# A change to a kernel

A Trainium2 kernel in raw Bass. Each change is traced through the code before it is run; then its result is given, and at the end why.

## The inputs

From the reference program:

~~~python
D_MODEL = 1024
BATCH = 1
SEQ = 512
DEPTH = 2
DEC_BATCH = 8
DEC_SEQ = 4
PAST_LEN = 512
PAGE_SIZE = 128
F32 = jnp.float32
D_SSM = D_MODEL // 2
D_ATTN = D_MODEL - D_SSM
SSM_GROUP = 16
N_SSM_GROUPS = D_SSM // SSM_GROUP
SSM_STATE = 64
HEAD_DIM = 64
N_HEADS = D_ATTN // HEAD_DIM
N_KV_HEADS = 2
N_REP = N_HEADS // N_KV_HEADS
N_IDX_HEADS = 8
IDX_DIM = 64
IDX_SCALE = (IDX_DIM ** -0.5) * (N_IDX_HEADS ** -0.5)
TOPK_MAX = 256
Q_BLOCK = 128
N_BUCKETS = 32
MAX_DISTANCE = 128
D_FF = 2816
N_EXPERTS = 8
TOP_K_EXPERTS = 2
D_FF_EXPERT = 1408
N_DENSE = (DEPTH + 1) // 2
N_MOE = DEPTH // 2
D_PLE = 256
LN_EPS = 1e-5
ALPHA = (2 * DEPTH) ** 0.25
BETA = (8 * DEPTH) ** -0.25
IN_SPLITS = (D_SSM, N_HEADS * HEAD_DIM, N_KV_HEADS * HEAD_DIM, N_KV_HEADS * HEAD_DIM,
             N_IDX_HEADS * IDX_DIM, IDX_DIM, N_IDX_HEADS)
D_IN = sum(IN_SPLITS)
kernel_name = 's5_dsa_hymba_deepnorm_step'
~~~

The reference program's inputs, by name, type and shape:

~~~text
x_prompt: float32 [1, 512, 1024]
x_sample: float32 [8, 4, 1024]
p_prompt: float32 [2, 1, 512, 256]
p_sample: float32 [2, 8, 4, 256]
cache_k: float32 [2, 40, 128, 2, 64]
cache_v: float32 [2, 40, 128, 2, 64]
cache_kidx: float32 [2, 40, 128, 64]
state_ssm_re: float32 [2, 8, 32, 64]
state_ssm_im: float32 [2, 8, 32, 64]
page_table: int32 [8, 4]
ln_emb_g: float32 [1024]
ln_emb_b: float32 [1024]
w_in: float32 [2, 1024, 1864]
ssm_a_re: float32 [2, 32, 64]
ssm_a_im: float32 [2, 32, 64]
ssm_log_dt: float32 [2, 32]
ssm_b_re: float32 [2, 32, 64, 16]
ssm_b_im: float32 [2, 32, 64, 16]
ssm_c_re: float32 [2, 32, 16, 64]
ssm_c_im: float32 [2, 32, 16, 64]
ssm_d: float32 [2, 512]
ssm_w_glu: float32 [2, 512, 1024]
rel_bias: float32 [32, 8]
w_out: float32 [2, 1024, 1024]
ln1_g: float32 [2, 1024]
ln1_b: float32 [2, 1024]
ffn_w_gate: float32 [1, 1024, 2816]
ffn_w_up: float32 [1, 1024, 2816]
ffn_w_down: float32 [1, 2816, 1024]
moe_w_router: float32 [1, 1024, 8]
moe_b_router: float32 [1, 8]
moe_w_gate: float32 [1, 8, 1024, 1408]
moe_w_up: float32 [1, 8, 1024, 1408]
moe_w_down: float32 [1, 8, 1408, 1024]
ple_w_gate: float32 [2, 1024, 1024]
ple_w_proj: float32 [2, 256, 1024]
ln2_g: float32 [2, 1024]
ln2_b: float32 [2, 1024]
~~~

## The kernel

This version passes the check below. Parts that the changes do not touch are left out, as marked.

~~~python
import math
import concourse.bass as bass
from concourse import mybir
from contextlib import ExitStack
DM, SEQ, L, NB, DT, PAST, PAGE = 1024, 512, 2, 8, 4, 512, 128
NS = NB * DT
T = SEQ + NS
KC = DM // 128
CH = 8
NC = SEQ // CH
G, GC, SN = 32, 16, 64
HG = G // 2
HP = HG // 2
CW = NB + NC
NH, HD = 8, 64
NQT = SEQ // 128
TOPK_P = min(256, SEQ // 4)
TOPK_S = min(256, (PAST + DT) // 4)
NPG = PAST // PAGE
NPOOL = NB * NPG + (NB * NPG + 3) // 4
FE, NE = 1408, 8
FT = FE // 128
ALPHA = (2 * L) ** 0.25
LN_EPS = 1e-5
IDX_SCALE = (64 ** -0.5) * (8 ** -0.5)
NEG = -1e30
GONE = -3.0e38
RING = 6
SLOT = FT * 128
BLOCK_JOBS = 2 * FT + KC
WIN_T = 15
PAR_F = 3 + 4 * GC + 2 * NB
BW = SEQ + 128
C_ID, C_CM, C_MC, C_EX, C_MW, C_OH, C_MS, C_TK, C_MT, C_OF = 0, 128, 256, 384, 640, 704, 832, 864, 1408, 1536
C_TI = C_OF + BW
C_E1, C_EC = C_TI + 5, C_TI + 13
C_END = C_TI + 21
CAP = 176
ORD = 1024
TT = 5
XROWS = (NE + 1) * CAP
def build(nc, io):
    fp32, i32 = mybir.dt.float32, mybir.dt.int32
    ALU, ACT, AX = mybir.AluOpType, mybir.ActivationFunctionType, mybir.AxisListType
    ctx = ExitStack()
    with ctx:
        def sb(name, shape, dt=fp32):
            return ctx.enter_context(nc.sbuf_tensor(name, shape, dt))
        def sem(name):
            return ctx.enter_context(nc.semaphore(name))
# ... lines 51 to 71 left out
        mkp = sb("mark_pool", [128, 1])
        m8x = sb("mark", [128, 1])
        ph = sb("phase", [128, 18340])
        idx = sb("idx", [128, 4 * TT], i32)
# ... lines 76 to 80 left out
            def __init__(self, t, at=0):
                self.t, self.at = t, at
            def __call__(self, n, rows=128, lo=0):
                self.at += n
                return self.t[lo:lo + rows, self.at - n:self.at]
        cut = Cut(ph)
        U = cut(G * CW).rearrange("p (g c) -> p g c", g=G)
        U2 = cut(G * NB).rearrange("p (g b) -> p g b", g=G)
# ... lines 89 to 93 left out
        BT = cut(2 * HP * 128).rearrange("p (k e n) -> p k e n", k=2, e=HP)
        CP = [cut(HP * (CH + 1) * GC).rearrange("p (e m c) -> p e m c", e=HP, c=GC) for _ in range(2)]
        BP = [cut(HP * CH * GC).rearrange("p (e m c) -> p e m c", e=HP, c=GC) for _ in range(2)]
        Bb = [cut(HP * GC).rearrange("p (e c) -> p e c", e=HP) for _ in range(2)]
        E = [cut(HP * NC).rearrange("p (e c) -> p e c", e=HP) for _ in range(2)]
        GM = [cut(HP * NC).rearrange("p (e c) -> p e c", e=HP) for _ in range(2)]
        GS = [cut(HP * NC).rearrange("p (e c) -> p e c", e=HP) for _ in range(2)]
        HW_ = NB + NC + 1
        H = [cut(HP * HW_).rearrange("p (e c) -> p e c", e=HP) for _ in range(2)]
        R8 = cut(HP * NC).rearrange("p (e c) -> p e c", e=HP)
        Y = cut(HG * CW).rearrange("p (g c) -> p g c", g=HG)
        hout = cut(2 * HP * (NB + 1)).rearrange("p (k e b) -> p k e b", k=2, e=HP)
        P = [cut((CH + 1) * HP).rearrange("p (m e) -> p m e", e=HP) for _ in range(2)]
# ... lines 107 to 109 left out
        T1 = cf[:, 2048:2048 + 1152]
        T2 = cf[:, 3200:3200 + 1152]
# ... lines 112 to 121 left out
        PT = cut(2 * NQT * 512).rearrange("p (g k c) -> p g k c", g=2, k=NQT)
# ... lines 123 to 133 left out
        SK = PAST + NS
# ... lines 135 to 168 left out
        gt = [xtok, ph[:, gt1_at:gt1_at + TT * DM].rearrange("p (t d) -> p t d", t=TT)]
# ... lines 170 to 173 left out
        NXZ = (XROWS + 127) // 128
        pair = [ctx.enter_context(nc.psum_tensor(f"pair{i}", [128, 1024], fp32)) for i in range(4)]
        def bank(i):
            return pair[i // 2][:, 512 * (i % 2):512 * (i % 2) + 512]
        def even(i):
            return pair[i][:, :].rearrange("p (h c) -> p h c", h=2)[:, :, 0:T // 2]
        udram = nc.dram_tensor("u_scratch", (4 * 128, T), fp32, kind="Internal")
        ydram = nc.dram_tensor("y_scratch", (4 * 128, T), fp32, kind="Internal")
        fdram = nc.dram_tensor("f_scratch", (NH, 128, BW), fp32, kind="Internal")
        xs = nc.dram_tensor("gathered_x", (XROWS + 2 * TT * 128, DM), fp32, kind="Internal")
        ys = nc.dram_tensor("gathered_y", (NE * CAP, DM), fp32, kind="Internal")
# ... lines 185 to 202 left out
        g_mm, h_ready, y_mm, y_ready = sem("g_mm"), sem("h_ready"), sem("y_mm"), sem("y_ready")
# ... lines 204 to 217 left out
        pt_in, r_mm, gts_ready, gb_mm, gb_ready = sem("p_in"), sem("r_mm"), sem("gts_ready"), sem("gb_mm"), sem("gb_ready")
        ple_used = sem("ple_used")
        gdiff, gexp = sem("gate_diff"), sem("gate_exp")
        hid_ready = sem("hid_ready")
        zero_set, xs_zero = sem("zero_set"), sem("xs_zero")
        xt_mm, xt_ready, sel_ready, rank_mm = sem("xt_mm"), sem("xt_ready"), sem("sel_ready"), sem("rank_mm")
        one_set, idx_ready, scattered, ov_ready = sem("one_set"), sem("idx_ready"), sem("scattered"), sem("ov_ready")
        flag_mm, flag_ready = sem("flag_mm"), sem("flag_ready")
        xg_in, silu_ready, y_free, ys_out = sem("xg_in"), sem("silu_ready"), sem("y_free"), sem("ys_out")
        gt_in = [sem(f"gt_in{tt}") for tt in range(TT)]
        gt_scaled, comb_ready = sem("gt_scaled"), sem("comb_ready")
        last_filled = [sem("last_filled0"), sem("last_filled1")]
        last_emptied = [sem("last_emptied0"), sem("last_emptied1")]
        stored, y_stored = sem("stored"), sem("y_stored")
        class Count:
            def __init__(self):
                self.n = [0] * 4
            def take(self, s):
                self.n[s] += 1
                return self.n[s]
        def experts(l):
            return 2 if l == 0 else NE
        def first_block(l):
            return 0 if l == 0 else 2
        LAYER_JOBS = WIN_T + 8 + 8 + 8
        JOBS = [0, LAYER_JOBS + BLOCK_JOBS * experts(0)]
        FFN_USES = [8, 8, 7, 7]
        def ffn_plan():
            seen = [0] * 4
            steps = [("up", f, (0, 1) if f % 2 == 0 else (2, 3)) for f in range(FT)]
            steps += [("down", m, ((2 + m) % 4,)) for m in range(KC)]
            for kind, i, ps in steps:
                yield kind, i, [(s, seen[s]) for s in ps]
                for s in ps:
                    seen[s] += 1
        def moe_plan():
            seen = [0] * 4
            steps = [("up", f, f % 4) for f in range(FT)] + [("down", i, (3, 0, 1, 2)[i]) for i in range(4)]
            steps += [("xg", 0, 3), ("xg", 1, 0), ("yg", 0, 1), ("yg", 1, 2)]
            for kind, i, s in steps:
                yield kind, i, s, seen[s]
                seen[s] += 1
        MOE_USES = [5, 5, 5, 4]
        C_ROWS = (128, CAP - 128)
        def banks(s, n):
            return pair[s][:, :].rearrange("p (h c) -> p h c", h=2)[:, :, 0:n]
        def uses_before(l, s):
            n = int(s < 2)
            for k in range(l):
                n += 12 + 2 * int(s < 2) + FFN_USES[s] * experts(k)
            return n
        def halves(t):
            return t.rearrange("p (h c) -> p h c", h=2)
        def bc(t, axis, n):
            t = t.unsqueeze(axis)
            shape = list(t.shape)
            shape[axis] = n
            return t.to_broadcast(shape)
        block = ctx.enter_context(nc.Block())
        @block.sync
        def _(sp):
            for kc in range(KC):
                sp.dma_start(x[:, kc, :], io["x_t"][:, kc, :]).then_inc(x_in[kc], 16)
            sp.dma_start(lnp[:, :, :], io["ln_p"]).then_inc(ln_in, 16)
            def load(n, cols, src):
                if n >= RING:
                    sp.wait_ge(jobs_begun, n - RING + 2)
                sp.dma_start(ring[:, n % RING, 0:cols], src).then_inc(w_loaded[n % RING], 16)
            for l in range(L):
                n = JOBS[l]
                for m in range(WIN_T - 1):
                    load(n + m, 1024, io["w_in_t"][l, m])
                load(n + WIN_T - 1, KC * 136, io["w_v_t"][l])
                n += WIN_T
                for m in range(8):
                    load(n + m, 512, io["w_glu_t"][l, m])
                for m in range(8):
                    load(n + 8 + m, 1024, io["w_out_t"][l, m])
                for m in range(8):
                    load(n + 16 + m, 1280, io["w_ple_t"][l, m])
                n += 24
                def blocks(n, first, count):
                    with sp.Fori(0, count) as e:
                        blk = e + first
                        for k in range(BLOCK_JOBS):
                            sp.wait_ge(jobs_begun, e * BLOCK_JOBS + (n + k - RING + 2))
                            if k < 2 * FT:
                                src, cols = io["w_gu_t"][bass.ds(blk, 1), k, :, :], 1024
                            else:
                                src, cols = io["w_dn_t"][bass.ds(blk, 1), k - 2 * FT, :, :], SLOT
                            sp.dma_start(ring[:, (n + k) % RING, 0:cols],
                                         src.rearrange("o p c -> p (o c)")).then_inc(w_loaded[(n + k) % RING], 16)
                blocks(n, first_block(l), experts(l))
                if l == 1:
                    sp.wait_ge(flag_ready, 1)
                    left = sp.value_load(flag[0:1, 0:1], min_val=0, max_val=2 * T)
                    with sp.If(left > 0):
                        blocks(n + BLOCK_JOBS * NE, first_block(l), NE)
            for kc in range(KC):
                sp.wait_ge(x_ready, KC * 2 * L + kc + 1)
                sp.dma_start(io["o_y"][:, kc, :], x[:, kc, :]).then_inc(y_stored, 16)
            sp.wait_ge(y_stored, 16 * KC)
        @block.gpsimd
        def _(pool):
# ... lines 322 to 334 left out
            for l in range(L):
# ... lines 336 to 345 left out
                for r in range(CH):
                    j = CH - 1 - r
                    rows = slice(GC * r, GC * r + GC)
                    pool.dma_start(U[rows, :, NB:CW], uv[:, :, NC * j:NC * j + NC]).then_inc(u_in, 16)
                    if j < DT:
                        pool.dma_start(U[rows, :, 0:NB], uv[:, :, SEQ + NB * j:SEQ + NB * j + NB]).then_inc(u_in, 16)
                    else:
                        jj = j - DT
                        pool.dma_start(U2[rows, :, :], uv[:, :, SEQ + NB * jj:SEQ + NB * jj + NB]).then_inc(u_in, 16)
                nc.gpsimd.memset(toep[:, :, :], 0.0).then_inc(toep_zero, 1)
                for hf in range(2):
                    v = 2 * l + hf
# ... lines 358 to 364 left out
                    if hf == 0:
                        pool.dma_start(ph[:, par_at:par_at + HP * PAR_F], io["ssm_t"][l, 1]).then_inc(par_in, 16)
                    pool.dma_start(io["o_h"][l, hf], hout[:, :, :, :].rearrange("p k e b -> p (k e b)")).then_inc(stored, 16)
                    pool.wait_ge(y_ready, v + 1)
                    if hf == 0:
                        nc.gpsimd.memset(toep[:, :, :], 0.0).then_inc(toep_zero, 1)
                    yv = ydram.ap().rearrange("(g h) c -> h g c", h=GC)[:, HG * hf:HG * hf + HG, :]
                    for t in range(CH):
                        rows = slice(GC * t, GC * t + GC)
                        pool.dma_start(yv[:, :, NC * t:NC * t + NC], Y[rows, :, NB:CW]).then_inc(y_out, 16)
                        if t < DT:
                            pool.dma_start(yv[:, :, SEQ + NB * t:SEQ + NB * t + NB], Y[rows, :, 0:NB]).then_inc(y_out, 16)
                pool.wait_ge(y_out, 16 * 12 * 2 * (l + 1))
                pool.dma_start(cat[:, 0:4, :], ydram.ap().rearrange("(k p) c -> p k c", p=128)).then_inc(y_in, 16)
                def load_pages(r, kinds, done):
                    with pool.Fori(0, 16) as i:
                        pg = pool.value_load(ptab[0:1, bass.ds(i + 16 * r, 1)], min_val=0, max_val=NPOOL - 1)
                        for dst, src in kinds:
                            pool.dma_start(dst[:, bass.ds(i, 1), :],
                                           src[l, bass.ds(pg, 1), :, :].rearrange("o p c -> p o c")).then_inc(done, 16)
                load_pages(0, ((pgs[0][2], io["c_i"]),), pages_in[0])
                load_pages(0, ((pgs[0][0], io["c_k"]), (pgs[0][1], io["c_v"])), pages_kv[0])
# ... lines 387 to 397 left out
                if l == 0:
                    nc.gpsimd.memset(zt, 0.0).then_inc(zero_set, 1)
                    pool.wait_ge(zero_set, 1)
                    for i in range(NXZ):
                        rows = min(128, XROWS - 128 * i)
                        pool.dma_start(xs.ap()[128 * i:128 * i + rows, :], zt[0:rows, :]).then_inc(xs_zero, 16)
            nc.gpsimd.memset(one[:, :], 1.0).then_inc(one_set, 1)
            pool.wait_ge(xt_ready, TT)
            pool.wait_ge(idx_ready, 1)
# ... lines 407 to 410 left out
                                            xtok[0:rows, tt, :], None).then_inc(scattered, 16)
            pool.wait_ge(scattered, 16 * 2 * TT)
            def load_rows(e):
                src = xs.ap()[0:XROWS, :].rearrange("(e c) d -> e c d", c=CAP)[bass.ds(e, 1), :, :]
                pool.dma_start(xgt[:, 0, :], src[:, 0:128, :].rearrange("o c d -> c (o d)")).then_inc(xg_in, 16)
                pool.dma_start(xgt[0:C_ROWS[1], 1, :], src[:, 128:CAP, :].rearrange("o c d -> c (o d)")).then_inc(xg_in, 16)
            load_rows(0)
            nc.gpsimd.memset(mkp[:, 0:1], 0.0).then_inc(y_free, 1)
            base = [uses_before(1, s) + 12 + int(s < 2) + int(s in (0, 3)) for s in range(4)]
            with pool.Fori(0, NE) as e:
                pool.wait_ge(filled[0], e * MOE_USES[0] + base[0])
                load_rows(e + 1)
                for s in (1, 2):
                    pool.wait_ge(emptied[s], e * MOE_USES[s] + (base[s] + MOE_USES[s]))
                dst = ys.ap().rearrange("(e c) d -> e c d", c=CAP)[bass.ds(e, 1), :, :]
                pool.dma_start(dst[:, 0:128, :].rearrange("o c d -> c (o d)"), ygt[:, 0, :]).then_inc(ys_out, 16)
                pool.dma_start(dst[:, 128:CAP, :].rearrange("o c d -> c (o d)"), ygt[0:C_ROWS[1], 1, :]).then_inc(ys_out, 16)
                pool.wait_ge(ys_out, e * 32 + 32)
                nc.gpsimd.memset(mkp[:, 0:1], 0.0).then_inc(y_free, 1)
            for tt in range(TT):
                rows = 128 if tt < 4 else NS
                for k in range(2):
                    col = 2 * TT + 2 * tt + k
                    pool.indirect_dma_start(gt[k][0:rows, tt, :], None, ys.ap(),
                                            bass.IndirectOffsetOnAxis(ap=idx[0:rows, col:col + 1].bitcast(mybir.dt.uint32), axis=0)).then_inc(gt_in[tt], 16)
            pool.wait_ge(stored, 16 * 6 * L)
        @block.tensor
        def _(pe):
            mm = nc.tensor.matmul
            c = Count()
            def begin(s):
                n = c.take(s)
                if n > 1:
                    pe.wait_ge(emptied[s], n - 1)
                return n
            def all_empty():
                for s in range(4):
                    if c.n[s]:
                        pe.wait_ge(emptied[s], c.n[s])
            def product(s, w, kcs, rhs, split, rows=128, note=None, norm=None):
                for half, (a, b) in enumerate(((0, split), (split, T))):
                    for i, kc in enumerate(kcs):
                        if norm is not None and half == 0:
                            pe.wait_ge(x_ready, KC * norm + kc + 1)
                        last = mm(pair[s][0:rows, 512 * half:512 * half + b - a], w(kc), rhs(kc)[:, a:b],
                                  start=(i == 0), stop=(i == len(kcs) - 1))
                        if note is not None and half == 0 and i == 0:
                            last.then_inc(note, 1)
                last.then_inc(filled[s], 1)
            def job(n, s, cols, kcs, rhs, split=T // 2, norm=None):
                begin(s)
                pe.wait_ge(w_loaded[n % RING], 16 * (n // RING + 1))
                product(s, lambda kc: ring[:, n % RING, cols * kc:cols * kc + 128], kcs, rhs, split, note=jobs_begun, norm=norm)
            def layer_norm(k):
                end = k == 2 * L
                def total(s, t, tiles, ready, done):
                    for kc in tiles:
                        ready(kc)
                        for h in range(2):
                            o = pair[s][:, 512 * h:512 * h + T // 2]
                            last = mm(o, ones[:, :], t(kc)[:, T // 2 * h:T // 2 * h + T // 2],
                                      start=(kc == tiles[0]), stop=(kc == tiles[-1]))
                    last.then_inc(done, 1)
# ... lines 474 to 490 left out
            for h in range(NH):
# ... lines 492 to 494 left out
                mm(p[:, 0:512], relb[0:32, h, :], cst[0:32, C_OF:C_OF + 512], start=True, stop=True)
                mm(p[:, 512:512 + 128], relb[0:32, h, :], cst[0:32, C_OF + 512:C_OF + BW], start=True, stop=True).then_inc(f_mm, 1)
            pe.wait_ge(tk_ready, 1)
            pe.wait_ge(f_ready, NH)
            mm(pair[2][:, 0:512], reltk, cst[:, C_TK:C_TK + 512], start=True, stop=True)
            mm(pair[2][:, 512:512 + NS], reltk, cst[:, C_TK + 512:C_TK + SK], start=True, stop=True).then_inc(bs_mm, 1)
            for l in range(L):
                n = JOBS[l]
# ... lines 503 to 519 left out
                for hf in range(2):
# ... lines 521 to 535 left out
                        e, lo = g // 2, 64 * (g % 2)
                        o = pair[2 + g % 2][0:GC, 128 * e:128 * e + 128]
                        for k in range(2):
                            last = mm(o, Bb[k][lo:lo + 64, e], CP[k][lo:lo + 64, e, 0:CH].rearrange("p m c -> p (m c)"),
                                      start=(k == 0), stop=(k == 1))
                    last.then_inc(kd_mm, 1)
                    pe.wait_ge(bt_ready, v)
                    pe.wait_ge(u_in, 256 * (l + 1))
                    pe.wait_ge(u_zero, l + 1)
                    for k in range(2):
                        for gl in range(HG):
                            e, lo, g = gl // 2, 64 * (gl % 2), HG * hf + gl
                            mm(bank(k)[lo:lo + 64, NC * e:NC * e + NC], BT[:, k, e, lo:lo + 64], U[:, g, NB:CW],
                               start=True, stop=True)
                            last = mm(bank(2)[lo:lo + 64, 64 * k + NB * e:64 * k + NB * e + NB], BT[0:64, k, e, lo:lo + 64],
                                      U2[0:64, g, :], start=True, stop=True)
                    last.then_inc(g_mm, 1)
                    pe.wait_ge(h_ready, v)
                    pe.wait_ge(toep_in, 128 * v)
                    for gl in range(HG):
                        e, lo, g = gl // 2, 64 * (gl % 2), HG * hf + gl
                        o = bank(4 + 2 * (gl % 2) + e // 6)[:, CW * (e % 6):CW * (e % 6) + CW]
                        mm(o, toep[:, HP * (gl % 2) + e, :], U[:, g, :], start=True, stop=False)
                        for k in range(2):
                            last = mm(o, CP[k][lo:lo + 64, e, 1:CH + 1].rearrange("p m c -> p (m c)"),
                                      H[k][lo:lo + 64, e, 0:CW], start=False, stop=(k == 1))
                    last.then_inc(y_mm, 1)
                pe.wait_ge(y_ready, 2 * l + 2)
                pe.wait_ge(hout_ready, 2 * l + 2)
                ni, nl, npt = 8 * 3 * l, 8 * NQT * l, 20 * l
                for b in range(NQT):
                    w = 128 * (b + 1)
                    qs = slice(128 * b, 128 * b + 128)
                    for h in range(NH):
# ... lines 570 to 576 left out
                        hide = nosel[:, 0:w] if b else cst[:, C_CM:C_CM + 128]
                        mm(o, negid, hide, start=False, stop=True).then_inc(lg_mm, 1)
                        nl += 1
                    if b + 1 < NQT:
                        for h in range(NH):
# ... lines 582 to 584 left out
                            mm(bank(ni % 2)[:, 0:w + 128], qi[lo:lo + 64, h // 2, 128 * b + 128:128 * b + 256], kin[lo:lo + 64, 0:w + 128],
                               start=True, stop=True).then_inc(idx_mm, 1)
                            ni += 1
                    else:
                        pe.wait_ge(lg_used, nl)
                        pe.wait_ge(relu_ready, ni)
                        mm(bank(4)[:, 0:NS], cst[0:NH, C_OH:C_OH + 128], wn[0:NH, SEQ:T], start=True, stop=True).then_inc(wr_mm, 1)
                        pe.wait_ge(qz_ready, l + 1)
                        for r in range(2):
# ... lines 594 to 596 left out
                            for bi in range(4):
                                mm(bank(0)[32 * bi:32 * bi + 32, :], lz[:, 32 * bi:32 * bi + 32],
                                   pgI[:, 4 * bi:4 * bi + 4, :], start=True, stop=True)
                            mm(bank(1)[:, 0:NS], lz, kin[:, SEQ:T], start=True, stop=True).then_inc(si_mm, 1)
                            if r == 0:
                                pe.wait_ge(wr_ready, l + 1)
# ... lines 603 to 722 left out
                    def rows_in(i):
                        s = (3, 0)[i]
                        for q_ in range(4):
                            kc = 4 * i + q_
                            o = pair[s][:, 512 * (q_ // 2) + CAP * (q_ % 2):][:, 0:CAP]
                            for ct, rows in enumerate(C_ROWS):
                                last = nc.tensor.transpose(o[:, 128 * ct:128 * ct + rows], xgt[0:rows, ct, 128 * kc:128 * kc + 128],
                                                           cst[0:rows, C_ID:C_ID + rows])
                        last.then_inc(filled[s], 1)
# ... lines 732 to 737 left out
                        def held(s, seen):
                            pe.wait_ge(emptied[s], e * MOE_USES[s] + (c0[s] + seen))
                        def tile_in(k):
                            nn = n + k
                            pe.wait_ge(w_loaded[nn % RING], e * (16 * BLOCK_JOBS // RING) + 16 * (nn // RING + 1))
                            return ring[:, nn % RING, :]
# ... lines 744 to 800 left out
        def _(act):
            A = nc.scalar.activation
            steps = [0]
            c = Count()
            def link(ins):
                steps[0] += 1
                ins.then_inc(act_step, 1)
                act.wait_ge(act_step, steps[0])
            def got(s):
                act.wait_ge(filled[s], c.take(s))
# ... lines 811 to 834 left out
            def step_exp(v):
                act.wait_ge(par_in, 16 * v)
                A(sm[:, 0, :], par[:, 2, :], ACT.Exp).then_inc(ldt, 1)
            def radius(v):
                act.wait_ge(theta, 2 * v - 1)
                A(sm[:, 3, :], sm[:, 1, :], ACT.Exp)
                A(sm[:, 4, :], sm[:, 1, :], ACT.Exp, scale=float(CH)).then_inc(expd, 1)
            def angle(v):
                act.wait_ge(theta, 2 * v)
                A(sm[:, 5:7, :], sm[:, 7:9, :], ACT.Sin).then_inc(sincos, 1)
            for l in range(L):
# ... lines 846 to 893 left out
                def sample_relu(r):
                    act.wait_ge(si_mm, 2 * l + r + 1)
                    if r:
                        act.wait_ge(sc_mm, 2 * l + 1)
                    A(rls[:, 0:PAST], bank(0), ACT.Relu)
                    A(rls[:, PAST:SK], bank(1)[:, 0:NS], ACT.Relu).then_inc(srelu, 1)
# ... lines 900 to 979 left out
                def dense_blocks(count):
                    c0 = list(c.n)
                    with act.Fori(0, count) as e:
                        for kind, f, ps in ffn_plan():
                            if kind == "up":
                                (s, seen), (s2, seen2) = ps
                                act.wait_ge(filled[s], e * FFN_USES[s] + (c0[s] + seen + 1))
                                if f >= 2:
                                    act.wait_ge(emptied[s2], e * FFN_USES[s2] + (c0[s2] + seen2))
                                A(halves(sg[:, f % 2, :]), even(s), ACT.Silu).then_inc(emptied[s], 1)
                    for s in range(4):
                        c.n[s] += FFN_USES[s] * count
                if l == 0:
                    dense_blocks(2)
                else:
                    def rows_in(i, s):
                        A(xg[:, 4 * i:4 * i + 4, :].rearrange("p (h k) c -> p h (k c)", h=2), banks(s, 2 * CAP), ACT.Copy).then_inc(emptied[s], 1)
                    for i, s in enumerate((3, 0)):
                        got(s)
                        rows_in(i, s)
                    c0 = list(c.n)
                    with act.Fori(0, NE) as e:
                        for kind, i, s, seen in moe_plan():
# ... lines 1003 to 1005 left out
                            if kind == "up":
                                if i >= 2:
                                    s2 = (i - 2) % 4
                                    act.wait_ge(emptied[s2], e * MOE_USES[s2] + (c0[s2] + (i - 2) // 4 + 1))
                                A(sg[:, i % 2, 0:CAP], pair[s][:, 0:CAP], ACT.Silu).then_inc(silu_ready, 1)
                            elif kind == "xg":
                                rows_in(i, s)
                            else:
                                if i == 0:
                                    act.wait_ge(y_free, e + 1)
                                A(ygt[0:C_ROWS[i], i, :], pair[s][0:C_ROWS[i], :], ACT.Copy).then_inc(emptied[s], 1)
                    for s in range(4):
                        c.n[s] += MOE_USES[s] * NE
                    for tt in range(TT):
                        rows = 128 if tt < 4 else NS
                        act.wait_ge(gt_in[tt], 32)
                        A(gt[0][0:rows, tt, :], gt[0][0:rows, tt, :], ACT.Copy, scale=g01[0:rows, tt, 0:1]).then_inc(gt_scaled, 1)
                    for kc in range(KC):
                        c.take(kc % 4)
                    act.wait_ge(flag_ready, 1)
                    left = act.value_load(flag[0:1, 0:1], min_val=0, max_val=2 * T)
                    with act.If(left > 0):
                        for e in range(NE):
                            act.wait_ge(gb_mm, e + 1)
                            A(gb[:, e, :], pair[2 + e % 2][:, 0:T], ACT.Copy).then_inc(gb_ready, 1)
# ... lines 1031 to 1033 left out
        def _(dve):
            V = nc.vector
            sums_done = [0]
            MAGIC = 1.5 * 2.0 ** 23
            TWO_PI = (6.28125, 1.93500518798828125e-3, 2 * math.pi - 6.28125 - 1.93500518798828125e-3)
            steps = [0]
            c = Count()
            def link(ins):
                steps[0] += 1
                ins.then_inc(dve_step, 1)
                dve.wait_ge(dve_step, steps[0])
            def got(s):
                dve.wait_ge(filled[s], c.take(s))
            def layer_norm(k):
# ... lines 1048 to 1050 left out
                for kc in range(KC):
                    V.tensor_tensor(halves(src[:, kc, :]), halves(src[:, kc, :]), even(0),
                                    ALU.subtract).then_inc(centred if kc < KC - 1 else m[0], 1)
                dve.wait_ge(f[1], n[1])
                ins = V.tensor_scalar(halves(rst), even(1), LN_EPS, None, ALU.add)
# ... lines 1056 to 1059 left out
                for kc in range(KC):
                    V.tensor_tensor(src[:, kc, :], src[:, kc, :], rst, ALU.mult).then_inc(scaled, 1)
            def cmul(o, a, b, t1, t2, negate_im=False):
                V.tensor_tensor(t1, a[0], b[0], ALU.mult)
                link(V.tensor_tensor(t2, a[1], b[1], ALU.mult))
                link(V.tensor_tensor(o[0], t1, t2, ALU.subtract))
                V.tensor_tensor(t1, a[0], b[1], ALU.mult)
                link(V.tensor_tensor(t2, a[1], b[0], ALU.mult))
                if negate_im:
                    link(V.scalar_tensor_tensor(o[1], t1, -1.0, t2, ALU.mult, ALU.subtract))
                else:
                    link(V.tensor_tensor(o[1], t1, t2, ALU.add))
            def add_up(m, before):
                if m == 0:
                    return
                if m > 1:
                    dve.wait_ge(summed, before + m - 1)
                V.tensor_tensor(rst, acc[:, 0, :] if m == 1 else rst, acc[:, m, :], ALU.add).then_inc(summed, 1)
            def top(vals, work, eight, k, pad=None, between=None):
                src, n = vals, vals.shape[1]
                for i in range(k // 8):
                    link(V.max(eight, src))
                    link(V.match_replace(work[:, 0:n], eight, src, GONE))
                    if between is not None:
                        between(i)
                    src = work[:, 0:n]
                if k % 8:
                    link(V.max(eight, src))
                    link(V.memset(eight[:, k % 8:8], pad))
                    link(V.match_replace(work, eight, work, GONE))
# ... lines 1090 to 1096 left out
            for l in range(L):
# ... lines 1098 to 1100 left out
                for hf in range(2):
# ... lines 1102 to 1144 left out
                    def powers(o, base, n, **kw):
                        t1 = T1[:, 0:HP * n * GC].rearrange("p (e m c) -> p e m c", e=HP, m=n)
                        t2 = T2[:, 0:HP * n * GC].rearrange("p (e m c) -> p e m c", e=HP, m=n)
                        cmul(o, [bc(P[k][:, 0:n, :].rearrange("p m e -> p e m"), 3, GC) for k in range(2)],
                             [bc(t, 2, n) for t in base], t1, t2, **kw)
                    powers(BP, Bb, CH)
                    V.memset(m8x[:, 0:1], 0.0).then_inc(bp_ready, 1)
                    if hf:
                        dve.wait_ge(y_mm, v - 1)
                    powers(CP, [pB[:, 2], pB[:, 3]], CH + 1, negate_im=True)
                    V.memset(m8x[:, 0:1], 0.0).then_inc(cp_ready, 1)
                    a, b_ = [r_(6), r_(5)], [r_(19), r_(20)]
                    for o in ([r_(19), r_(20)], [r_(21), r_(22)], [E[k][:, :, 0] for k in range(2)]):
# ... lines 1158 to 1162 left out
                        t2 = T2[:, 0:HP * w].rearrange("p (e c) -> p e c", e=HP)
                        cmul([E[k][:, :, w:2 * w] for k in range(2)], [E[k][:, :, 0:w] for k in range(2)],
                             [E[k][:, :, w - 1:w].to_broadcast([128, HP, w]) for k in range(2)], t1, t2)
                        w *= 2
                    link(V.tensor_copy(R8, bc(r_(4), 2, NC)))
                    link(V.memset(R8[:, :, 0:1], 0.0))
                    for k in range(2):
                        V.memset(H[k][:, :, NB:NB + 1], 0.0)
                        V.tensor_copy(H[k][:, :, 0:NB], pH[:, k])
                    dve.wait_ge(g_mm, v)
                    g_in = [bank(k).rearrange("p (e c) -> p e c", e=HP) for k in range(2)]
                    t1 = T1[:, 0:HP * NC].rearrange("p (e c) -> p e c", e=HP)
                    t2 = T2[:, 0:HP * NC].rearrange("p (e c) -> p e c", e=HP)
                    V.tensor_tensor(t1, E[0], g_in[0], ALU.mult)
                    link(V.tensor_tensor(t2, E[1], g_in[1], ALU.mult))
                    link(V.tensor_tensor(GM[0], t1, t2, ALU.add))
                    V.tensor_tensor(t1, E[0], g_in[1], ALU.mult)
                    link(V.tensor_tensor(t2, E[1], g_in[0], ALU.mult))
                    link(V.tensor_tensor(GM[1], t1, t2, ALU.subtract))
                    flat = lambda t: t.rearrange("p e c -> p (e c)")
                    for k in range(2):
                        ins = V.tensor_tensor_scan(flat(GS[k]), flat(R8), flat(GM[k]), 0.0, ALU.mult, ALU.add)
                    link(ins)
                    cmul([H[k][:, :, NB + 1:] for k in range(2)], E, GS, t1, t2)
                    V.memset(m8x[:, 0:1], 0.0).then_inc(h_ready, 1)
                    t1 = T1[:, 0:HP * NB].rearrange("p (e c) -> p e c", e=HP)
                    t2 = T2[:, 0:HP * NB].rearrange("p (e c) -> p e c", e=HP)
                    if hf or l:
                        dve.wait_ge(stored, 16 * (2 * l + hf + 4 * l))
                    so = [hout[:, k, :, 1:NB + 1] for k in range(2)]
                    cmul(so, [bc(P[k][:, DT, :], 2, NB) for k in range(2)], [pH[:, k] for k in range(2)], t1, t2)
                    for k in range(2):
                        V.tensor_tensor(so[k], so[k], bank(2)[:, 64 * k:64 * k + 64].rearrange("p (e b) -> p e b", e=HP), ALU.add)
                        ins = V.tensor_copy(hout[:, k, :, 0:1], H[k][:, :, NB + NC:NB + NC + 1])
                    ins.then_inc(hout_ready, 1)
                dve.wait_ge(tok_ready, 2 * l + 2)
                dve.wait_ge(rbias_in, 16)
                dve.wait_ge(y_ready, 2 * l + 2)
                dve.wait_ge(stored, 16 * (2 * (l + 1) + 4 * l))
                V.tensor_scalar(negid, ident, NEG, None, ALU.mult).then_inc(hide_ready, 1)
                def scores(b, ni):
                    w = 128 * (b + 1)
# ... lines 1205 to 1215 left out
                def choose(b):
                    w = 128 * (b + 1)
                    top(sc[:, 0:w], wk, m8, TOPK_P)
                    V.tensor_tensor(nosel[:, 0:w], wk[:, 0:w], sc[:, 0:w], ALU.is_equal).then_inc(hide_ready, 1)
# ... lines 1220 to 1262 left out
                GLU_AT = (9, 12, 15, TOPK_S)
                def glu(i):
                    if i not in GLU_AT:
                        return
                    m = 2 * GLU_AT.index(i)
                    s = m % 4
                    got(s)
                    dve.wait_ge(emptied[s + 1], c.take(s + 1))
                    V.tensor_tensor(halves(cat[:, m // 2, :]), halves(sg[:, m // 2 % 2, :]), even(s), ALU.mult).then_inc(emptied[s], 1)
# ... lines 1272 to 1293 left out
                if l == 1:
# ... lines 1295 to 1349 left out
                    link(V.tensor_tensor(b01, b01, ix01, ALU.add))
                    V.tensor_copy(idx[:, 0:2 * TT], ixf(b01)).then_inc(idx_ready, 1)
                    link(V.tensor_scalar(over, rank, float(CAP), None, ALU.is_ge))
                    link(V.tensor_tensor(over, over, sel, ALU.mult))
# ... lines 1354 to 1366 left out
                def dense_blocks(count):
                    c0 = list(c.n)
                    with dve.Fori(0, count) as e:
                        for kind, i, ps in ffn_plan():
                            def count_(s, seen):
                                return e * FFN_USES[s] + (c0[s] + seen + 1)
                            if kind == "up":
# ... lines 1374 to 1378 left out
                                if l == 0:
                                    V.memset(m8x[:, 0:1], 0.0).then_inc(hid_ready, 1)
                                else:
                                    V.tensor_tensor(hid[:, i, :], hid[:, i, :], gb[:, bass.ds(e, 1), :].rearrange("p o t -> p (o t)"),
# ... lines 1383 to 1394 left out
                else:
# ... lines 1396 to 1398 left out
                    with dve.Fori(0, NE) as e:
                        for kind, i, s, seen in moe_plan():
                            if kind == "up":
                                dve.wait_ge(silu_ready, e * FT + i + 1)
                                V.tensor_tensor(hidg[:, i, :], sg[:, i % 2, 0:CAP], pair[s][:, 512:512 + CAP], ALU.mult).then_inc(emptied[s], 1)
                            elif kind == "down":
                                dve.wait_ge(filled[s], e * MOE_USES[s] + (c0[s] + seen + 1))
                                V.tensor_copy(yT[:, 2 * i:2 * i + 2, :], banks(s, CAP)).then_inc(emptied[s], 1)
                    for s in range(4):
                        c.n[s] += MOE_USES[s] * NE
                    for tt in range(TT):
                        rows = 128 if tt < 4 else NS
                        dve.wait_ge(gt_scaled, tt + 1)
                        V.scalar_tensor_tensor(gt[0][0:rows, tt, :], gt[1][0:rows, tt, :], g01[0:rows, tt, 1:2], gt[0][0:rows, tt, :],
                                               ALU.mult, ALU.add).then_inc(comb_ready, 1)
                    for kc in range(KC):
                        s = kc % 4
                        got(s)
                        V.tensor_tensor(acc[:, kc, :], acc[:, kc, :], pair[s][:, 0:T], ALU.add).then_inc(emptied[s], 1)
                        dve.wait_ge(emptied[s], c.n[s])
                        add_up(kc, sums_done[0])
                    sums_done[0] += KC - 1
                    for s in range(4):
# ... lines 1422 to 1426 left out
                if l == L - 1:
                    V.memset(m8x[:, 0:1], 0.0).then_inc(acc_ready, 1)
                layer_norm(2 + 2 * l)
def _bucket(dist):
    import numpy as np
    n = np.maximum(dist, 0)
    big = 16 + (np.log(np.maximum(n, 1).astype(np.float32) / np.float32(16)) / np.float32(math.log(8.0)) * np.float32(16)).astype(np.int32)
    return np.where(n < 16, n, np.minimum(big, 31))
# ... lines 1435 to 1443 left out
    ys = np.arange(NS)
# ... lines 1445 to 1462 left out
def _tokens(prompt, sample):
    import numpy as np
    f = prompt.shape[-1]
    a = np.concatenate([prompt.reshape(NC, CH, f).transpose(1, 0, 2).reshape(SEQ, f),
                        sample.transpose(1, 0, 2).reshape(NS, f)], 0)
    return np.ascontiguousarray(a.T.reshape(f // 128, 128, T).transpose(1, 0, 2))
def _tiles(w):
    k, m = w.shape
    return w.reshape(k // 128, 128, m // 128, 128).transpose(2, 1, 0, 3).reshape(m // 128, 128, k)
def _vec(v):
    return v.reshape(-1, 128).T
_OUTS = {"o_y": (128, KC, T), "o_k": (L, 128, T), "o_v": (L, 128, NQT + 1, 128), "o_ki": (L, 64, T),
         "o_h": (L, 2, 128, 2 * HP * (NB + 1))}
def _layout(a):
# ... lines 1477 to 1490 left out
    o["rel_tk"] = np.tile(a["rel_bias"][:, 4 * (row // 16 % 2) + row // 4 % 4], (4, 1))
    win, wv, glu, wo, ple, ssm = [], [], [], [], [], []
    qcols = np.concatenate([np.arange(64) + 64 * h for i in range(4) for h in (i, i + 4)])
    rows = np.concatenate([np.arange(512), 512 + qcols])
# ... lines 1495 to 1501 left out
        gt = _tiles(a["ssm_w_glu"][l])
# ... lines 1503 to 1506 left out
        for hf in range(2):
# ... lines 1508 to 1518 left out
    def block(g, u_, d):
        gu.append(np.stack([_tiles(g), _tiles(u_)], 1).reshape(2 * FT, 128, DM))
        dn.append(_tiles(d))
# ... lines 1522 to 1529 left out
    o["c_i"] = np.tile(a["cache_kidx"].transpose(0, 1, 3, 2), (1, 1, 2, 1))
    o["consts"] = _consts()
    return {k: np.ascontiguousarray(v) for k, v in o.items()}
def _split(t):
    return t[:, :SEQ].T, t[:, SEQ:].T.reshape(DT, NB, -1).transpose(1, 0, 2)
def kernel(**inputs):
# ... lines 1536 to 1540 left out
    io = {k: nc.dram_tensor(k, v.shape, mybir.dt.from_np(v.dtype), kind="ExternalInput").ap() for k, v in arrays.items()}
    io.update({k: nc.dram_tensor(k, s, mybir.dt.float32, kind="ExternalOutput").ap() for k, s in _OUTS.items()})
# ... lines 1543 to 1561 left out
~~~

## The check

Each version is built for the chip and then run in the instruction-level simulator with its race detector on. The run must end, and the outputs must be finite and agree with the reference within bounds. A version can fail by a data race, a semaphore race, a deadlock, NaN or inf, wrong values, a read of memory that it has not written, or a refusal by the build. The simulator fills memory that was never written with NaN and refuses most reads of bytes that still belong to an earlier tile.

## Change 1, to the kernel above

~~~diff
--- before.py
+++ after.py
@@ -224,7 +224,7 @@
         one_set, idx_ready, scattered, ov_ready = sem("one_set"), sem("idx_ready"), sem("scattered"), sem("ov_ready")
         flag_mm, flag_ready = sem("flag_mm"), sem("flag_ready")
         xg_in, silu_ready, y_free, ys_out = sem("xg_in"), sem("silu_ready"), sem("y_free"), sem("ys_out")
-        gt_in = [sem(f"gt_in{tt}") for tt in range(TT)]
+        gt_in = [[sem(f"gt_in{k}_{tt}") for tt in range(TT)] for k in range(2)]
         gt_scaled, comb_ready = sem("gt_scaled"), sem("comb_ready")
         last_filled = [sem("last_filled0"), sem("last_filled1")]
         last_emptied = [sem("last_emptied0"), sem("last_emptied1")]
@@ -417,22 +417,28 @@
             load_rows(0)
             nc.gpsimd.memset(mkp[:, 0:1], 0.0).then_inc(y_free, 1)
             base = [uses_before(1, s) + 12 + int(s < 2) + int(s in (0, 3)) for s in range(4)]
-            with pool.Fori(0, NE) as e:
+            def fetch(k):
+                for tt in range(TT):
+                    rows = 128 if tt < 4 else NS
+                    col = 2 * TT + 2 * tt + k
+                    pool.indirect_dma_start(gt[k][0:rows, tt, :], None, ys.ap(),
+                                            bass.IndirectOffsetOnAxis(ap=idx[0:rows, col:col + 1].bitcast(mybir.dt.uint32), axis=0)).then_inc(gt_in[k][tt], 16)
+            def rows_in_and_out(e, last=False):
                 pool.wait_ge(filled[0], e * MOE_USES[0] + base[0])
                 load_rows(e + 1)
+                if last:
+                    fetch(0)
                 for s in (1, 2):
                     pool.wait_ge(emptied[s], e * MOE_USES[s] + (base[s] + MOE_USES[s]))
                 dst = ys.ap().rearrange("(e c) d -> e c d", c=CAP)[bass.ds(e, 1), :, :]
                 pool.dma_start(dst[:, 0:128, :].rearrange("o c d -> c (o d)"), ygt[:, 0, :]).then_inc(ys_out, 16)
                 pool.dma_start(dst[:, 128:CAP, :].rearrange("o c d -> c (o d)"), ygt[0:C_ROWS[1], 1, :]).then_inc(ys_out, 16)
                 pool.wait_ge(ys_out, e * 32 + 32)
-                nc.gpsimd.memset(mkp[:, 0:1], 0.0).then_inc(y_free, 1)
-            for tt in range(TT):
-                rows = 128 if tt < 4 else NS
-                for k in range(2):
-                    col = 2 * TT + 2 * tt + k
-                    pool.indirect_dma_start(gt[k][0:rows, tt, :], None, ys.ap(),
-                                            bass.IndirectOffsetOnAxis(ap=idx[0:rows, col:col + 1].bitcast(mybir.dt.uint32), axis=0)).then_inc(gt_in[tt], 16)
+            with pool.Fori(0, NE - 1) as e:
+                rows_in_and_out(e)
+                pool.sem_inc(y_free, 1)
+            rows_in_and_out(NE - 1, last=True)
+            fetch(1)
             pool.wait_ge(stored, 16 * 6 * L)
         @block.tensor
         def _(pe):
@@ -542,17 +548,19 @@
                     pe.wait_ge(bt_ready, v)
                     pe.wait_ge(u_in, 256 * (l + 1))
                     pe.wait_ge(u_zero, l + 1)
-                    for k in range(2):
-                        for gl in range(HG):
-                            e, lo, g = gl // 2, 64 * (gl % 2), HG * hf + gl
-                            mm(bank(k)[lo:lo + 64, NC * e:NC * e + NC], BT[:, k, e, lo:lo + 64], U[:, g, NB:CW],
-                               start=True, stop=True)
-                            last = mm(bank(2)[lo:lo + 64, 64 * k + NB * e:64 * k + NB * e + NB], BT[0:64, k, e, lo:lo + 64],
-                                      U2[0:64, g, :], start=True, stop=True)
-                    last.then_inc(g_mm, 1)
-                    pe.wait_ge(h_ready, v)
+                    for part in range(2):
+                        for k in range(2):
+                            for gl in range(HP * part, HP * part + HP):
+                                e, lo, g = gl // 2, 64 * (gl % 2), HG * hf + gl
+                                mm(bank(k)[lo:lo + 64, NC * e:NC * e + NC], BT[:, k, e, lo:lo + 64], U[:, g, NB:CW],
+                                   start=True, stop=True)
+                                last = mm(bank(2)[lo:lo + 64, 64 * k + NB * e:64 * k + NB * e + NB], BT[0:64, k, e, lo:lo + 64],
+                                          U2[0:64, g, :], start=True, stop=True)
+                        last.then_inc(g_mm, 1)
                     pe.wait_ge(toep_in, 128 * v)
                     for gl in range(HG):
+                        if gl % HP == 0:
+                            pe.wait_ge(h_ready, 2 * (v - 1) + gl // HP + 1)
                         e, lo, g = gl // 2, 64 * (gl % 2), HG * hf + gl
                         o = bank(4 + 2 * (gl % 2) + e // 6)[:, CW * (e % 6):CW * (e % 6) + CW]
                         mm(o, toep[:, HP * (gl % 2) + e, :], U[:, g, :], start=True, stop=False)
@@ -1018,7 +1026,7 @@
                         c.n[s] += MOE_USES[s] * NE
                     for tt in range(TT):
                         rows = 128 if tt < 4 else NS
-                        act.wait_ge(gt_in[tt], 32)
+                        act.wait_ge(gt_in[0][tt], 16)
                         A(gt[0][0:rows, tt, :], gt[0][0:rows, tt, :], ACT.Copy, scale=g01[0:rows, tt, 0:1]).then_inc(gt_scaled, 1)
                     for kc in range(KC):
                         c.take(kc % 4)
@@ -1169,22 +1177,25 @@
                     for k in range(2):
                         V.memset(H[k][:, :, NB:NB + 1], 0.0)
                         V.tensor_copy(H[k][:, :, 0:NB], pH[:, k])
-                    dve.wait_ge(g_mm, v)
-                    g_in = [bank(k).rearrange("p (e c) -> p e c", e=HP) for k in range(2)]
-                    t1 = T1[:, 0:HP * NC].rearrange("p (e c) -> p e c", e=HP)
-                    t2 = T2[:, 0:HP * NC].rearrange("p (e c) -> p e c", e=HP)
-                    V.tensor_tensor(t1, E[0], g_in[0], ALU.mult)
-                    link(V.tensor_tensor(t2, E[1], g_in[1], ALU.mult))
-                    link(V.tensor_tensor(GM[0], t1, t2, ALU.add))
-                    V.tensor_tensor(t1, E[0], g_in[1], ALU.mult)
-                    link(V.tensor_tensor(t2, E[1], g_in[0], ALU.mult))
-                    link(V.tensor_tensor(GM[1], t1, t2, ALU.subtract))
                     flat = lambda t: t.rearrange("p e c -> p (e c)")
-                    for k in range(2):
-                        ins = V.tensor_tensor_scan(flat(GS[k]), flat(R8), flat(GM[k]), 0.0, ALU.mult, ALU.add)
-                    link(ins)
-                    cmul([H[k][:, :, NB + 1:] for k in range(2)], E, GS, t1, t2)
-                    V.memset(m8x[:, 0:1], 0.0).then_inc(h_ready, 1)
+                    for part in range(2):
+                        es = slice(HP // 2 * part, HP // 2 * part + HP // 2)
+                        dve.wait_ge(g_mm, 2 * (v - 1) + part + 1)
+                        g_in = [bank(k).rearrange("p (e c) -> p e c", e=HP)[:, es] for k in range(2)]
+                        t1 = T1[:, 0:HP // 2 * NC].rearrange("p (e c) -> p e c", c=NC)
+                        t2 = T2[:, 0:HP // 2 * NC].rearrange("p (e c) -> p e c", c=NC)
+                        E_, GM_, GS_ = ([t[:, es] for t in ts] for ts in (E, GM, GS))
+                        V.tensor_tensor(t1, E_[0], g_in[0], ALU.mult)
+                        link(V.tensor_tensor(t2, E_[1], g_in[1], ALU.mult))
+                        link(V.tensor_tensor(GM_[0], t1, t2, ALU.add))
+                        V.tensor_tensor(t1, E_[0], g_in[1], ALU.mult)
+                        link(V.tensor_tensor(t2, E_[1], g_in[0], ALU.mult))
+                        link(V.tensor_tensor(GM_[1], t1, t2, ALU.subtract))
+                        for k in range(2):
+                            ins = V.tensor_tensor_scan(flat(GS_[k]), flat(R8[:, es]), flat(GM_[k]), 0.0, ALU.mult, ALU.add)
+                        link(ins)
+                        cmul([H[k][:, es, NB + 1:] for k in range(2)], E_, GS_, t1, t2)
+                        V.memset(m8x[:, 0:1], 0.0).then_inc(h_ready, 1)
                     t1 = T1[:, 0:HP * NB].rearrange("p (e c) -> p e c", e=HP)
                     t2 = T2[:, 0:HP * NB].rearrange("p (e c) -> p e c", e=HP)
                     if hf or l:
@@ -1409,6 +1420,7 @@
                     for tt in range(TT):
                         rows = 128 if tt < 4 else NS
                         dve.wait_ge(gt_scaled, tt + 1)
+                        dve.wait_ge(gt_in[1][tt], 16)
                         V.scalar_tensor_tensor(gt[0][0:rows, tt, :], gt[1][0:rows, tt, :], g01[0:rows, tt, 1:2], gt[0][0:rows, tt, :],
                                                ALU.mult, ALU.add).then_inc(comb_ready, 1)
                     for kc in range(KC):
~~~

### Trace

1. Hunks, in order.
 - `gt_in` goes from 5 semaphores to two lists of 5.
 - Pool: the last expert is peeled out of the Fori. `fetch(0)` (reads `ys`, writes `gt[0]`, which is `xtok`) moves before the last stores to `ys`, and `fetch(1)` stays after them. The loop's `y_free` memset becomes `pool.sem_inc(y_free, 1)`, and the last increment goes.
 - PE: the state matmuls into banks 0, 1 and 2 are split into two parts, each incrementing `g_mm`. The `h_ready` wait moves into the y loop, twice per half.
 - Act: waits `gt_in[0][tt]` at 16.
 - DVE: the scan chain over `E, GM, GS, R8, H, T1, T2` runs in two parts, each waiting on `g_mm` and incrementing `h_ready`.
 - DVE: gains a wait on `gt_in[1][tt]` at 16 before the combine.

2. `gt_in` counts. Each semaphore now receives one gather of 16. Act waits 16 on list 0 before scaling `gt[0]`. DVE waits `gt_scaled` and then 16 on list 1 before reading `gt[1]`. One DMA per semaphore means that no other increment can fill the count. Five more semaphores are added; the full total is not printed.

3. `y_free`. The setup memset gives 1, and the Fori adds 7 for e=0..6, so 8. Act waits `e + 1`, at most 8 for e=7, so the dropped ninth increment has no printed waiter. Could the sequencer increment be counted before the setup memset's? It runs after `ys_out` reaches 32, which needs `ygt` filled by Act, which waited `y_free` at 1. Ordered. It also follows `pool.wait_ge(ys_out, e * 32 + 32)`, so the `ygt` reads are complete.

4. Peeled call with e=7: `filled[0]` waits 7*5+base[0], as before. `load_rows(8)` takes slice 8 of the 9 in XROWS = 9*176. The `ys` slice is 7 of 8. `ys_out` waits 7*32+32 = 256, from 8 trips of 32. All match.

5. `fetch(0)` and `xtok`. Its former scatter reads are finished, by `pool.wait_ge(scattered, 16 * 2 * TT)`. The `idx` columns 10 and up are written in unprinted DVE lines; any DVE write made before the MoE loop is covered from trip 0 through the `emptied` waits. Whether other views alias `xtok` is not printed.

6. `fetch(0)` and `ys`. Experts 0..6 are stored and waited: at e=6 the wait is 224. The rows of expert 7 are not stored yet. Could slot 0 name one? If slot 0 always holds the lower expert of the two it stops at expert 6; if it holds the higher or the better-scoring one, it can read unwritten rows. The columns are formed in lines left out, as is what an overflowed token gathers.

 The source operand is `ys.ap()` as a whole, and the two stores to slice 7 are issued without waiting on `gt_in[0]`. The Trainium skill's DMA page says that two DMAs on one queue are not ordered without the completion semaphore. On actual rows this depends on unseen lines; on the whole operand it is an unordered read and write. It stays open.

7. PE state parts. HG = 16, HP = 8. Part 0 takes gl = 0..7, so e = 0..3; part 1 takes gl = 8..15, so e = 4..7. `bank(k)[lo:lo + 64, NC * e:NC * e + NC]` with NC = 64 puts part 0 in columns 0..255 and part 1 in columns 256..511 of the same bank, for k=0 (bank 0) and k=1 (bank 1). With lo = 0 and 64, both parts write all four quadrants.

8. Counts. At v=1, part 0 raises `g_mm` to 1 and part 1 to 2. DVE waits 2*(v-1)+part+1, which is 1 and then 2; at v=2, 3 and 4; at v=4 (last), 7 and 8. PE waits the same values on `h_ready` at gl = 0 and gl = 8. No cycle: PE issues both `g_mm` increments before it waits on `h_ready`.

9. What does PE do between the two `g_mm` increments? After `last.then_inc(g_mm, 1)` of part 0 it goes straight into part 1: `mm(bank(k)[...])` with no wait. DVE, released at `g_mm` = 1, runs `V.tensor_tensor(t1, E_[0], g_in[0], ALU.mult)` with `g_in` = `bank(k)...[:, es]`, es = 0:4, reading columns 0..255 of bank 0 on 128 partitions.

 PE's first eight bank-0 writes of part 1 go to columns 256..511 of bank 0. The bytes are disjoint, but bank and quadrants are the same. Next, DVE reads `g_in[1]` in bank 1 while PE writes bank 1 for k=1. No wait orders either pair: DVE's part 0 needs only `g_mm` = 1, and PE needs nothing from DVE until `h_ready`.

10. Does the disjointness of columns save it? The Trainium skill's PSUM page states that a TensorE write and a VectorE read in one bank × quadrant at once are a `PSUM_COLLISION`, disjoint columns included, with wrong data for the reader. Before the change, the single `g_mm` increment followed all 32 writes to banks 0 and 1, so DVE read only after PE had left them. That separation is gone. `start=True` clears only written bits, so part 0's data are not erased; the fault is the simultaneous access.

11. Bank 2. DVE reads it only for `so[k]`, after its part 1 wait on `g_mm` = 2v, when all its writes are done. No conflict.

12. DVE arithmetic. `R8[:, :, 0:1]` is 0, so the scan restarts at every e; beginning part 1 at e=4 with initial 0.0 gives the same values. Slices of four whole e-rows flatten contiguously. T1 and T2 are reused across parts behind `link`. Each half of `H` is ready at its own `h_ready`, and PE reads e = 0..3 while DVE writes e = 4..7: disjoint SBUF bytes. `hout` is formed after both parts.

13. y matmuls. `toep_in` is now waited before `h_ready`; both still precede the matmuls that need them. The y banks are 4 to 7, which the scan does not touch. The next half's writes to banks 0 and 1 follow the last `h_ready` wait, which follows the last `g_in` read.

14. Weighing. The bank conflict of step 9 arises in layer 0, first half, on the straight path and on every half after it. DVE is released while PE still has 16 matmuls of part 1 into banks 0 and 1. The unordered gather of step 6 comes much later and rests partly on unseen indices. Both are accesses that nothing orders. A data race is expected, the PSUM banks 0 and 1 being met first. A pass would need the checker to judge PSUM by bytes alone and slot 0 never to reach expert 7.

Verdict before the run: it fails with a data race (chance of passing: 27 in 100).

### Result

The version failed with a data race.

~~~text
PsumBankConflict: PSUM bank conflict (core 0): DVE READ(pair0) and the earlier PE WRITE(pair0) both use PSUM bank 0, partitions 0-31, and nothing orders them: the earlier instruction is PE instruction #404 and engine DVE is only synchronized with PE instructions through #395.
Prior Instruction I-2105 :  PE Matmult out=[dt.float32@pair0_set+384:[[1024, 64], [1, 64]]] in=[dt.float32@phase_set+872:[[18340, 128], [1, 64]], dt.float32@phase_set+6040:[[18340, 128], [1, 64]]] start_tensor_calc=True stop_tensor_calc=True tile_size=(128, 64) tile_position=(0, 0) 
Current Instruction I-8147 : DVE TensorTensor wait:S[g_mm]>=1 out=[dt.float32@cat_set+2048:[[4352, 128], [1, 256]]] in=[dt.float32@phase_set+11928:[[18340, 128], [1, 256]], dt.float32@pair0_set:[[1024, 128], [1, 256]]] op=AluOpType.mult 
~~~

## Trying a fix

Step 9 found it. The DVE read of `pair0` columns 0..255 waits only for `g_mm` >= 1, PE #395. PE #404 writes at +384, so e=6, `gl` = 12, in part 1 of bank 0. Bank 1 has the same slip. Each part needs a bank of its own, holding both k; a wait would undo the overlap.

~~~diff
--- before.py
+++ after.py
@@ -553,5 +553,6 @@
                             for gl in range(HP * part, HP * part + HP):
                                 e, lo, g = gl // 2, 64 * (gl % 2), HG * hf + gl
-                                mm(bank(k)[lo:lo + 64, NC * e:NC * e + NC], BT[:, k, e, lo:lo + 64], U[:, g, NB:CW],
+                                at = NC * (HP // 2 * k + e % (HP // 2))
+                                mm(bank(part)[lo:lo + 64, at:at + NC], BT[:, k, e, lo:lo + 64], U[:, g, NB:CW],
                                    start=True, stop=True)
                                 last = mm(bank(2)[lo:lo + 64, 64 * k + NB * e:64 * k + NB * e + NB], BT[0:64, k, e, lo:lo + 64],
@@ -1182,5 +1183,5 @@
                         es = slice(HP // 2 * part, HP // 2 * part + HP // 2)
                         dve.wait_ge(g_mm, 2 * (v - 1) + part + 1)
-                        g_in = [bank(k).rearrange("p (e c) -> p e c", e=HP)[:, es] for k in range(2)]
+                        g_in = [bank(part).rearrange("p (k e c) -> p k e c", k=2, c=NC)[:, k] for k in range(2)]
                         t1 = T1[:, 0:HP // 2 * NC].rearrange("p (e c) -> p e c", c=NC)
                         t2 = T2[:, 0:HP // 2 * NC].rearrange("p (e c) -> p e c", c=NC)
~~~

Part 0 fills bank 0 and part 1 bank 1, each with k=0 in columns 0..255 and k=1 in 256..511. DVE reads bank 0 while PE writes only banks 1 and 2, and reads bank 1 after `g_mm` = 2v. Offsets end at 512 and no count moves. The remaining risk is `fetch(0)` beside the last stores to `ys`: it may be judged a race, or slot 0 may name expert 7. That keeps the chance moderate. Chance of passing: 62 in 100.

The patched version passed the check.

The run confirms the bank split; on a chip the patched version was not run. The patch cures the fault: DVE reads bank 0 while PE writes banks 1 and 2. No order is added and no overlap given up. Holding both k in one bank is a choice; only separate banks for the two parts are needed. The check accepted `fetch(0)` with the whole `ys.ap()`, which does not prove slot 0 safe for other inputs.

## Why change 1 failed

The rule that decides is the check's own, by bank and partitions. The Trainium skill's PSUM page says the same of a TensorE write and a VectorE read in one bank × quadrant. Such a collision on a chip raises an error and mostly gives the reader wrong data, so the change is unsafe there whenever the two accesses overlap in time; the changed version was not run on a chip.

The trace in hindsight. The forecast was right. Steps 9 and 10 decided it, and they hold.

Step 6 rested on left-out index lines, and step 5 partly so. The first run stopped before the gather. The patched version still issues `fetch(0)` with the whole `ys.ap()` before the last stores, and it passed. So on the check's inputs that gather brought no race report and no NaN, and the worry of step 6 did not come true there. Whether slot 0 can name expert 7 for other inputs still rests on the left-out lines.

To carry over. When one completion increment is split so that a reader can start on half of a PSUM result, check that the producer's remaining writes go to other banks (or other quadrants), or that a wait orders them after the read; disjoint columns of one bank are not enough.
